# A change to a kernel

A Trainium2 kernel in raw Bass. Each change is traced through the code before it is run; then its result is given, and at the end why.

## The inputs

From the reference program:

~~~python
D_MODEL = 1024
BATCH = 1
SEQ = 512
DEPTH = 1
DN_HEADS = 4
DN_HEAD_DIM = 128
DN_WIDTH = DN_HEADS * DN_HEAD_DIM
DN_CONV = 5
DN_CHUNK = 64
N_DIR = 2
SWA_Q_HEADS = 8
SWA_KV_HEADS = 2
SWA_HEAD_DIM = 64
SWA_WIDTH = SWA_Q_HEADS * SWA_HEAD_DIM
SWA_KV_WIDTH = SWA_KV_HEADS * SWA_HEAD_DIM
WINDOW = 128
BLOCK = 128
ROPE_THETA = 10000.0
EPS = 1e-6
MIX_WIDTH = DN_WIDTH + SWA_WIDTH
SPLITS = (DN_WIDTH, DN_WIDTH, DN_WIDTH, DN_WIDTH, N_DIR * DN_HEADS, N_DIR * DN_HEADS,
          SWA_WIDTH, SWA_KV_WIDTH, SWA_KV_WIDTH, SWA_WIDTH)
IN_WIDTH = 4 * DN_WIDTH + 2 * N_DIR * DN_HEADS + 2 * SWA_WIDTH + 2 * SWA_KV_WIDTH
MIX_WIDTH_2 = D_MODEL
ATT_WIDTH = MIX_WIDTH_2 // 2
GMLP_WIDTH = MIX_WIDTH_2 - ATT_WIDTH
ATT_HEAD_DIM = 64
N_ATT_HEADS = ATT_WIDTH // ATT_HEAD_DIM
N_GMLP_GROUPS = 8
GMLP_GROUP_DIM = GMLP_WIDTH // N_GMLP_GROUPS
CHUNK = 128
Q_BLOCK = 128
D_FF = 2816
CONV_WIDTH = 3
Q_END = ATT_WIDTH
K_END = 2 * ATT_WIDTH
V_END = 3 * ATT_WIDTH
def setup_inputs(seed=0):
    out = dict(first_inputs(seed))
    for name, value in second_inputs(seed + 1).items():
        if name != "x":
            out[name + "_2"] = value
    return out
def setup_inputs(seed=0):
    import zlib
    import numpy as np
    out = dict(_drawn_inputs(seed))
    spreads = {}
    factors = {'norm_w': 3.627,
     'dn_out_norm_w': 5.81,
     'swa_q_norm_w': 8.0,
     'swa_k_norm_w': 8.0,
     'swa_sinks': 8.0,
     'norm_mix_g_2': 3.922,
     'gmlp_norm_g_2': 31.745,
     'norm_ffn_g_2': 13.064,
     'conv_b_2': 27.709,
     'norm_final_g_2': 21.596,
     'b_spatial_2': 4.2,
     'b_forget_2': 3.957}
    for name, (base, spread) in spreads.items():
        noise = np.random.default_rng([zlib.crc32(name.encode()), seed]).standard_normal(out[name].shape)
        drawn = base * np.exp(spread * noise) if base else spread * noise
        out[name] = __import__('jax').numpy.asarray(drawn.astype(out[name].dtype))
    for name, factor in factors.items():
        out[name] = (out[name] * factor).astype(out[name].dtype)
    return out
~~~

## The kernel

This version passes the check below. Parts that the changes do not touch are left out, as marked.

~~~python
import math
import numpy as np
import concourse.bass as bass
from concourse import mybir
F32 = mybir.dt.float32
F32R = mybir.dt.float32r
BF16 = mybir.dt.bfloat16
ALU = mybir.AluOpType
ACT = mybir.ActivationFunctionType
AX = mybir.AxisListType
KB = 1024
BASE = 16512
# ... lines 13 to 114 left out
    def at(self, key):
        return self.sem, self.value.get(key, 1)
# ... lines 117 to 119 left out
    def wait_ge(self, sem, value):
        if self.seen.get(sem.name, 0) < value:
            self.seen[sem.name] = value
            self.e.wait_ge(sem, value)
class Ring:
    def __init__(self, emptied, held, at):
        self.emptied, self.held, self.at = emptied, held, at
# ... lines 127 to 134 left out
        self.at[key] = (b, self.emptied[b])
# ... lines 136 to 140 left out
def program(nc, x, xt, wflat, cfd, ppd, prd, wsd, tbd, out):
    psum = [nc.alloc_psum_tensor(f"bank{i}", [128, 512], F32) for i in range(8)]
# ... lines 143 to 226 left out
        at = dict(zip(("XZ", "DD", "MR", "DT"), at))
# ... lines 228 to 272 left out
    P2 = [zb(f"p2{i}", [128, 512 - 128 * i], F32, (125, 127, 128.5, 129.5)[i]) for i in range(4)]
# ... lines 274 to 316 left out
    fa_p, fa_a, fa_v, fa_g, fa_l = mark("fa_p"), mark("fa_a"), mark("fa_v"), mark("fa_g"), mark("fa_l")
# ... lines 318 to 332 left out
    hs = lambda t_, h: t_[:, h * 128:(h + 1) * 128]
# ... lines 334 to 346 left out
    do = lambda *a: ORDER.append(a)
# ... lines 348 to 591 left out
    while step(gs):
        pass
    do("kd_first", 1)
    emptied[4], emptied[5], emptied[6], emptied[7] = (swa_a, ("pt", 31)), (swa_v, ("mx", 31)), (swa_a, ("pt", 30)), (swa_v, ("o", 3))
# ... lines 596 to 669 left out
        scan_av(d, 3)
        do("scan_oq", d, 3)
        do("scan_out", d, 3)
        step(gp, 2)
    do("x_again")
    BI.over((2, 4, 0, 1))
    ga, gb = dn_post(0), dn_post(3)
    step(ga)
    step(gb)
    for tb in range(4):
        G.take(("tok", U_OUT, tb), (resid, (U_OUT, tb)), True)
    w_ahead(U_OUT + 2)
    do("tok", U_OUT, 0, "m1", SLOTM, 512)
    for g in (gp, ga):
        while step(g):
            pass
    BI.over((3, 5, 6, 7))
    w_ahead(U_OUT + 3)
    for tb in range(2):
        do("tok_b", U_OUT, 1, "m1", SLOTM, 512, tb)
    for tb in (1, 2):
        split("m1", tb, 0)
    while step(gb):
        pass
    for tb in (2, 3):
        do("tok_b", U_OUT, 1, "m1", SLOTM, 512, tb)
    do("b2_load")
    split("m1", 0, 0)
    w_ahead(U_OUT + 4)
    for tb in (1, 2, 0, 3):
        if tb == 0:
            split("m1", 3, 0)
        do("tok_b", U_OUT, 2, "m1", SLOTM, 512, tb)
    w_ahead(U_OUT + 5)
    do("tok", U_OUT, 3, "m1", SLOTM, 512)
    for tb in range(4):
        G.let_go(("tok", U_OUT, tb))
    def late(which, tb):
        split(which, tb, 0)
        split(which, tb, 1)
    def out_last(i, u0, src, which, ks):
        for tb in range(4):
            G.take(("tok", u0, tb), (resid, (u0, tb)), True)
        w_ahead(u0 + 2)
        do("last0", u0, src, ks)
        w_ahead(u0 + 3)
        for tb in range(4):
            if i == 2 and tb == 3:
                late(which, 1)
            do("last", u0, tb, src, ks)
            if tb == 3:
                w_ahead(u0 + 5)
            if tb:
                do("scale", i, tb - 1)
            do("resid", u0, tb, 1)
            G.let_go(("tok", u0, tb))
            if tb == 2 or tb == 3 and i == 1:
                late(which, tb - 2)
            do("stat", i, tb)
            if tb == 1:
                w_ahead(u0 + 4)
# ... lines 731 to 737 stand in the diff
    do("tok_a", U_V2, 0, "n1", SLOT0, 512)
    late("n1", 2)
    do("tok_a", U_V2, 1, "n1", SLOT0, 512)
    late("n1", 3)
    w_ahead(U_V2 + 3)
    for tb in (2, 3):
        for i in range(2):
            do("tok_b", U_V2, i, "n1", SLOT0, 512, tb)
    for i in (2, 3):
        w_ahead(U_V2 + i + 2)
        do("tok", U_V2, i, "n1", SLOT0, 512)
    for tb in range(4):
        G.let_go(("tok", U_V2, tb))
    w_ahead(U_F + 2)
    G.take(("ch", U_F), (fg_v, "lf0"))
    do("narrow", "n1")
    do("forget")
    def gmlp():
        do("gm_w")
        for n in range(6):
            if n < 4:
                do("gm_sq", n)
            if n > 1:
                do("gm_sum", n - 2)
            yield
        for n in range(4):
            do("gm_gain", n)
            yield
        do("gm_root")
        yield
        do("gm_rec")
        for n in range(4):
            do("gm_norm", n)
            if n % 2:
                yield
    def gm_units():
        for g in range(8):
            if g % 2 == 0:
                G.take(("gm", g), (gm_v, ("m", g + 1)))
            else:
                BANK[("gm", g)] = (BANK[("gm", g - 1)][0], None)
            do("gm", g)
            yield
    FA_S, FA_T, FA_O = (4, 5), 6, 7
    turn_bank = lambda n: FA_S[n % 2] if n > 29 else FA_T
    gg = gmlp()
    def qk_units(j):
        for what in range(2):
            u = U_QK2[j] + what
            w_ahead(u + 2)
            G.take(("ch", u), (qk_lo, ("k" if what else "q", j)))
            for part in range(4):
                do("ch_part", u, "n1", part)
                if part == 3:
                    do("qk2", j, what)
                    if what:
                        do("twice", j)
                        if j:
                            do("c_rows", j)
                yield
    def tok_parts(u0, name):
        for tb in range(4):
            G.take(("tok", u0, tb), (proj, (name, tb)))
        for i in range(4):
            w_ahead(u0 + i + 2)
            for tb in range(4):
                do("tok_b", u0, i, "n1", SLOT0, 512, tb)
                if i == 3 and u0 == U_VG:
                    do("gelu", u0, tb)
                yield
    for n, _ in enumerate(in_turn(qk_units(0), qk_units(1))):
# ... lines 809 to 814 stand in the diff
        if n == 9:
            do("q_again", 0)
            do("q_again", 1)
            do("c_rows", 0)
        if n == 11:
            G.over((0, 1, 2, 3))
        if n == 13:
            for b in FA_S + (FA_T, FA_O):
                BANK[("fa", b)] = (b, emptied[b])
            assert BANK[("ch", U_QK2[1] + 1)][0] not in FA_S + (FA_T, FA_O)
            do("fa_s", 0)
    pace = {n: 2 for n in range(7)}
    pace.update({7: 4, 8: 1, 9: 2, 10: 1, 11: 1, 12: 1})
    pace.update({13: 1, 14: 1, 15: 2})
    pace.update({n: 1 for n in range(16, 36)})
    sides = in_turn(tok_parts(U_VG, "vg"), qk_units(2), qk_units(3), tok_parts(U_U2, "u2"))
    for n in range(36):
        if 0 < n < 32:
            do("fa_s", n)
        if n > 6 and n % 4 == 3:
            do("fa_o", n // 4 - 1)
        if 3 <= n < 35:
            do("fa_t", n - 3)
        if n < 32:
            do("fa_exp", n)
        if 1 <= n < 33:
            do("fa_norm", n - 1)
        if 8 <= n < 28 and n % 2 == 0 or n > 32:
            step(gg)
        if 4 <= n < 28 and n % 4 == 0:
            do("q_again", n // 4 + 1)
        step(sides, pace.get(n, 0))
        if n == 33:
            do("gain", 2)
        if n in (28, 30, 32):
            do("fa_split", n // 2 - 14)
        if n in (29, 31, 33):
            do("fa_low", n // 2 - 14)
    assert not step(sides)
    for tb in range(4):
        do("gelu", U_U2, tb)
    while step(gg):
        pass
    emptied[4], emptied[5], emptied[6], emptied[7] = (fa_v, ("pt", 30)), (fa_v, ("pt", 31)), (fa_v, ("pt", 29)), (fa_v, ("o", 7))
    G.over((4, 5, 0, 1))
    for tb in range(4):
        G.take(("tok", U_OUT2, tb), (resid, (U_OUT2, tb)), True)
    G.over((2, 3, 6, 7))
    gg = gm_units()
    for i in range(4):
        w_ahead(U_OUT2 + i + 2)
        if i == 1:
            do("fa_split", 3)
            do("fa_last")
            while step(gg):
                pass
        if i == 2:
            for tb in range(4):
                split("m2", tb, 1)
        do("tok", U_OUT2, i, "m2", SLOT0, 512)
    for tb in range(4):
        G.let_go(("tok", U_OUT2, tb))
    G.over(range(8))
    out_last(2, U_OUT2 + 4, "m2", "n2", SLOT0)
    do("gain", 3)
    up_by = lambda u: (ffn_v, ((u - U_UP) // 2, (u - U_UP) % 2, 1))
    w_ahead(U_UP + 1)
    for u in (U_UP, U_UP + 1):
        G.take(("ch", u), up_by(u), True)
    do("pair", 0, U_UP)
    late("n2", 2)
    late("n2", 3)
    do("pair", 0, U_UP + 1)
    for u in (U_UP, U_UP + 1):
        do("pair", 1, u)
    w_ahead(U_UP + 3)
    for u in (U_UP, U_UP + 1):
        G.let_go(("ch", u))
    for j in range(1, 22):
        for half in range(2):
            u = U_UP + 2 * j + half
            w_ahead(u + 2)
            G.take(("ch", u), up_by(u))
            do("ch", u, "n2", 1)
            if half == 0:
                do("up_post", j - 1)
        if j >= 20:
            do("a_prep", j - 20)
    do("up_post", 21)
    for i in range(8):
        G.take(("down", i), None)
    for k in range(18):
        w_ahead(U_DOWN + k + 2)
        if k + 2 < 22:
            do("a_prep", k + 2)
        do("down", k)
    do("a_prep", 20)
    w_ahead(NU - 2)
    do("a_prep", 21)
    w_ahead(NU - 1)
    for tb in range(4):
        do("down_last", tb)
        do("finish", tb)
    do("end")
    def x_at(X, which, tb, half):
        slot = slot_of[which]
        a, d_ = slot[half * 4], slot[half * 4 + 2]
        ts = slice(tb * 128, (tb + 1) * 128)
        if slot[half * 4 + 3] == a + 3:
            return X[:, a:a + 4, ts]
        return X[:].rearrange("p (a b) n -> p a b n", b=2)[:, a // 2:d_ // 2 + 1:(d_ - a) // 2, :, ts]
    def x_from(b, which):
        if which == "m1":
            return psum[b][:, :].rearrange("p (a b n) -> p a b n", a=2, b=2)
        return psum[b][:, :].rearrange("p (k n) -> p k n", k=4)
    def pt_at(tile, qb):
# ... lines 931 to 937 stand in the diff
    unit0 = wflat[0:128 * 1024].rearrange("(p n) -> p n", p=128)
    def sync_engine(e):
        on = On(e)
        def load(u):
            on.wait_ge(*w_lo.at(u - NS)) if u >= NS else None
            if U_OUT <= u < U_OUT + NS:
                on.wait_ge(*swa_p.at(("s", 31)))
            src = wflat[starts[u]:starts[u] + 128 * widths[u]].rearrange("(p n) -> p n", p=128)
            e.dma_start(RAW[u % NS][:, 0:widths[u]], src).then_inc(s_w[u % NS], 16)
        def load_xt(k):
            e.dma_start(XT[:, k, :], xt[k * 128:(k + 1) * 128, :]).then_inc(s_xt[k], 16)
        def load_x(tb):
            e.dma_start(H[:, tb, :], xv[:, tb, :]).then_inc(s_x[tb], 16)
        def load_gain(name):
            a, w = PR[name]
            e.dma_start(GAIN[:], prd[a:a + w].partition_broadcast(128)).then_inc(s_gain, 16)
        def begin():
            load_xt(0)
            e.dma_start(RAW[0][:, 512:1024], unit0[:, 512:1024]).then_inc(s_w[0], 16)
            load_xt(1)
            load(1)
            load_xt(2)
            load_xt(3)
            on.wait_ge(s_xt[1], 16)
            for k in range(4, 8):
                load_xt(k)
            load(2)
            on.wait_ge(s_xt[5], 16)
            load(3)
            for tb in range(4):
                load_x(tb)
            e.dma_start(PT_[:, 8:NPP], ppd[:, 8:NPP]).then_inc(s_params, 16)
            e.dma_start(CT[:, 128:NCF], cfd[:, 128:NCF]).then_inc(s_const, 16)
            e.dma_start(RT[:], prd[0:NPR].partition_broadcast(128)).then_inc(s_params, 16)
        def x_again():
            for d in range(2):
                on.wait_ge(*scan_p.at(("av", d, 3)))
                on.wait_ge(*scan_v.at(("s", d, 2)))
            e.dma_start(H[:], xv).then_inc(s_xagain, 16)
        def b2_load():
            for cb in range(4):
                on.wait_ge(*inv_v.at(("t", cb, 1)))
            on.wait_ge(s_gain, 16)
            load_gain("norm_mix_g_2")
            on.wait_ge(*rope_v.at("ko"))
            for cb in range(4):
                on.wait_ge(*dn_v.at(("mix", cb)))
            on.wait_ge(*swa_g.at(3))
            e.dma_start(WS[:], wsd).then_inc(s_b2, 16)
            e.dma_start(TB[:], tbd).then_inc(s_b2, 16)
        def twice(j):
            if j > 1:
                on.wait_ge(*fa_p.at(("s", 8 * (j - 2) + 7)))
            X = KH2[j % 2]
            on.wait_ge(*qk_hi.at(("k", j, 1)))
            e.dma_start(X[64:128, 0, :].bitcast(F32), X[0:64, 0, :].bitcast(F32)).then_inc(s_twice[j % 2], 16)
            e.dma_start(X[0:64, 1, :].bitcast(F32), X[64:128, 1, :].bitcast(F32)).then_inc(s_twice[j % 2], 16)
        def c_rows(j):
            if j > 1:
                on.wait_ge(*fa_p.at(("s", 8 * (j - 2) + 7)))
            on.wait_ge(*fg_v.at("zero"))
# ... lines 999 to 1003 left out
        def q_again(h):
            i, half = h % 2, slice(64, 128) if h % 2 else slice(0, 64)
            if h > 1:
                on.wait_ge(*fa_p.at(("s", 4 * h - 5)))
# ... lines 1008 to 1010 left out
        def gain(i):
            on.wait_ge(*norm_v.at(("xs", i - 1, 3)))
            if i == 2:
                on.wait_ge(*fa_p.at(("s", 31)))
# ... lines 1015 to 1023 left out
    def pool_engine(e):
        on = On(e)
# ... lines 1026 to 1117 left out
        def fa_norm(n):
            qb, h = 3 - n % 4, n // 4
            p = P2[n % 4][:]
            on.wait_ge(*fa_v.at(("r", n)))
# ... lines 1122 to 1147 left out
    def scalar_engine(e):
        on = On(e)
# ... lines 1150 to 1327 left out
        def swa_t(n):
# ... lines 1329 to 1332 left out
            act(PMT[n % 2][:, 0:nk], psum[SWA_T[n % 2]][:, 0:nk], ACT.Copy, swa_a.up(("pt", n)))
        def kd_first(d):
# ... lines 1335 to 1338 left out
            for h in range(4):
                act(hs(SCAN[d]["KD"], h), hs(KT[:, cb, :], h), ACT.Copy, scan_a.up(("kd", d) if h == 3 else ("kd", d, h)),
# ... lines 1341 to 1343 left out
            on.wait_ge(*scan_p.at(("vn", d, r)))
            if r == 0:
                on.wait_ge(*inv_v.at(("t", 0, 1)))
                on.wait_ge(*swa_p.at(("s", 31)))
            act(SCAN[d]["VN"][:], psum[b][:, :], ACT.Copy, scan_a.up(("vn", d, r)))
        def scan_av(d, r):
            if r == 0:
                b, _ = BANK[("av", d, r)]
                on.wait_ge(*scan_p.at(("av", d, r)))
                on.wait_ge(*inv_v.at(("t", 3, 1)))
                act(O[:, chunk(d, r), :], psum[b][:, :], ACT.Copy, scan_a.up(("o0", d, r)))
        def scan_oq(d, r):
            if o_first(d, r):
                cb = chunk(d, r)
                b, _ = BANK[("qs", d, r)]
                on.wait_ge(*scan_p.at(("qs", d, r)))
                for h in range(4):
                    act(hs(O[:, cb, :], h), hs(psum[b], h), ACT.Copy, scan_a.up(("oq", d, r) if h == 3 else ("oq", d, r, h)),
                        scale=EG[:, d, cb, h:h + 1])
        def dn_sq(cb):
            on.wait_ge(*scan_v.at(o_last(cb)))
            for h in range(4):
                act(OT[:, h * 128:(h + 1) * 128], O[:, cb, h * 128:(h + 1) * 128], ACT.Square, dn_a.up(("sq", cb, h)),
                    accum_out=RO[:, cb, h:h + 1])
            on.wait_ge(*dn_a.at(("sq", cb, 3)))
            act(RO[:, cb, :], RO[:, cb, :], ACT.Sqrt, dn_a.up(("rms", cb)), bias=eps, scale=1.0 / 128)
        def forget():
            b, _ = BANK[("ch", U_F)]
            on.wait_ge(*dense.at((U_F, 0)))
            act(LG[:], psum[b][32:40, :], ACT.Copy, fg_a.up("low"))
            on.wait_ge(*fg_v.at("abs"))
            act(LG[:], LG[:], ACT.Exp, fg_a.up("exp"), scale=-1.0)
            on.wait_ge(*fg_a.at("exp"))
            act(LG[:], LG[:], ACT.Ln, fg_a.up("ln"), bias=1.0)
        def cum_a():
            b, _ = BANK["cum_a"]
            on.wait_ge(*fg_p.at("lt"))
            act(LT[:].rearrange("p t h -> p (t h)"), psum[b][:, 0:32], ACT.Copy, fg_a.up("lt"))
        def gelu(u0, tb):
            name, X = ("u2", U2) if u0 == U_U2 else ("vg", VG)
            b, _ = BANK[("tok", u0, tb)]
            on.wait_ge(*dense.at((u0 + 3, tb)))
            if u0 == U_U2:
                on.wait_ge(*gm_v.at(("ss", 3)))
            act(X[:, tb, :], psum[b][:, :], ACT.Gelu_apprx_tanh, proj.up((name, tb)))
        def qk2(j, what):
            u = U_QK2[j] + what
            b, _ = BANK[("ch", u)]
            on.wait_ge(*dense.at((u, 0)))
            if j > 1:
                on.wait_ge(*fa_p.at(("s", 8 * (j - 2) + 7)))
            X, name = ((QS, "q"), (KH2, "k"))[what]
            for i, half in ((0, slice(0, 64)), (1, slice(64, 128))):
                act(X[j % 2][half, i, :], psum[b][half, :], ACT.Copy, qk_hi.up((name, j, i)), scale=1.0 if what else 0.125)
        def fa_exp(n):
            qb, h = 3 - n % 4, n // 4
            nk = (qb + 1) * 128
            on.wait_ge(*fa_v.at(("mx", n)))
            if n > 3:
                on.wait_ge(*fa_p.at(("t", n - 4)))
            act(P2[n % 4][:], psum[FA_S[n % 2]][:, 0:nk], ACT.Exp, fa_a.up(("p", n)), bias=MX2[:, qb, h:h + 1],
                accum_out=DN2[:, qb, h:h + 1])
        def fa_t(n):
            qb, h = 3 - n % 4, n // 4
            on.wait_ge(*fa_p.at(("t", n)))
            if n == 0:
                on.wait_ge(*fg_v.at("lo"))
            elif n % 4 == 0:
                on.wait_ge(*fa_p.at(("o", h - 1)))
            act(pt_at(PTH, qb), pt_from(n), ACT.Copy, fa_a.up(("pt", n)))
        def fa_o_(h):
            lo = slice(0, 64) if h % 2 else slice(64, 128)
            to = slice(64, 128) if h % 2 else slice(0, 64)
            on.wait_ge(*fa_p.at(("o", h)))
            act(ATT[to, h // 2, :], psum[FA_O][lo, :], ACT.Copy, fa_a.up(("o", h)))
        def fa_split(j):
            on.wait_ge(*fa_v.at(("o", 2 * j + 1)))
            on.wait_ge(*dense.at((U_U2 + 1, 3)))
            act(XH[:, j, :], ATT[:, j, :], ACT.Copy, x_hi.up(("m2", j)))
        def gm_root():
            on.wait_ge(*gm_v.at(("ss", 3)))
            act(VSS[:], VSS[:], ACT.Sqrt, gm_a.up("root"), bias=eps, scale=1.0 / 64)
        def up_post(j):
            for half, T_, c in ((0, TA, j), (1, TGG, 22 + j)):
                u = U_UP + 2 * j + half
                b, _ = BANK[("ch", u)]
                on.wait_ge(*dense.at((u, 0)))
                if j == 0:
                    on.wait_ge(*x_lo.at(("n2", 3, 1)))
                elif j > 1:
                    on.wait_ge(*ffn_v.at(("ac", j - 2)))
                act(T_[j % 2][:], psum[b][:, :], ACT.Identity, ffn_a.up((j, half)), scale=pp("conv_w_2", 88 + c), bias=pp("conv_b_2", c))
            on.wait_ge(*ffn_v.at((j, 1, 1)))
            act(TGG[j % 2][:], TGG[j % 2][:], ACT.Silu, ffn_a.up(("silu", j)))
        def a_prep(k):
            on.wait_ge(*ffn_v.at(("ac", k)))
            if k >= NA:
                on.wait_ge(*dense.at((U_DOWN + k - NA, 0)))
            else:
                on.wait_ge(*x_lo.at(("n2", 3, 1)))
            act(AH[k % NA][:], AC[:, k, :], ACT.Copy, act_hi.up(k))
        def finish(tb):
            for n in range(2):
                on.wait_ge(*fin_v.at(("h", tb, n)))
                on.wait_ge(*dense.at((U_DOWN - 1, 0)))
                act(OUT[:, tb, n * 512:(n + 1) * 512], H[:, tb, n * 512:(n + 1) * 512], ACT.Square, fin_a.up(("sq", tb, n)),
                    accum_out=SF[:, tb, n:n + 1])
            on.wait_ge(*fin_v.at(("ss", tb)))
            act(SF[:, tb, 2:3], SF[:, tb, 2:3], ACT.Sqrt, fin_a.up(("rms", tb)), bias=eps, scale=1.0 / D)
            if tb == 3:
                on.wait_ge(*fin_g.at("hg"))
                on.wait_ge(*fin_v.at(("r", 3)))
                act(OUT[:, 3, 0:512], HG[:], ACT.Copy, fin_a.up("out"), scale=SF[:, 3, 2:3])
                on.wait_ge(*fin_a.at("out"))
            else:
                on.wait_ge(*fin_v.at(("out", tb, 0)))
            e.dma_start(ov[:, tb, 0:512], OUT[:, tb, 0:512]).then_inc(s_out[0], 16)
        return dict(begin=begin, x_split=x_split, rms_row=rms_row, prep=prep, prep_half=prep_half, stat=stat, split=split, conv_copy=conv_copy, silu=silu, square=square, qsum=qsum, qexp=qexp, to_tok=to_tok,
                    gate1=gate1, gate2=gate2, rope_sq=rope_sq, rope_root=rope_root, rope_keys=rope_keys, rope_t=rope_t, tok=tok, tok_end=tok_end, z_silu=z_silu, inv_decay=inv_decay, inv_mr=inv_mr,
                    inv_x=inv_x, inv_d=inv_d, swa_e=swa_e, swa_t=swa_t, kd_first=kd_first, scan_v=scan_vn, scan_av=scan_av, scan_oq=scan_oq,
                    dn_sq=dn_sq, forget=forget, cum_a=cum_a, gelu=gelu, qk2=qk2, fa_exp=fa_exp, fa_t=fa_t, fa_o=fa_o_, fa_split=fa_split,
                    gm_root=gm_root, up_post=up_post,
                    a_prep=a_prep, finish=finish)
    def vector_engine(e):
        on = On(e)
        def tt(out_, a, b, op, up):
            return e.tensor_tensor(out_, a, b, op).then_inc(up, 1)
        def ts(out_, a, s1, s2, op0, up, *op1):
            return e.tensor_scalar(out_, a, s1, s2, op0, *op1).then_inc(up, 1)
# ... lines 1473 to 1714 left out
        def scan_ks(d, r):
# ... lines 1716 to 1720 left out
            for h in range(4):
                stt(hs(VB, h), hs(psum[b], h), col(NBEG, d, cb, h), hs(VB, h), ALU.mult, ALU.add,
                    scan_v.up(("rhs", d, r) if h == 3 else ("rhs", d, r, h)))
        def scan_s(d, r):
# ... lines 1725 to 1731 left out
            for h in range(4):
                up = scan_v.up(("s", d, r) if h == 3 else ("s", d, r, h))
                if r:
                    stt(hs(W["S"], h), hs(W["S"], h), col(EL, d, cb, h), hs(psum[b], h), ALU.mult, ALU.add, up)
                else:
                    e.tensor_copy(hs(W["S"], h), hs(psum[b], h)).then_inc(up, 1)
        def scan_oq(d, r):
# ... lines 1739 to 1745 left out
            for h in range(4):
                stt(hs(o, h), hs(psum[b], h), col(EG, d, cb, h), hs(o, h), ALU.mult, ALU.add,
# ... lines 1748 to 1778 left out
                    on.wait_ge(*proj.at(("v2h", tb)))
                    tt(v4[:, :, 0, 64:128], p4[:, :, 0], v4[:, :, 0, 0:64].bitcast(F32), ALU.subtract, v_lo.up((tb, 0)))
                    tt(v4[:, :, 1, 0:64], p4[:, :, 1], v4[:, :, 1, 64:128].bitcast(F32), ALU.subtract, v_lo.up((tb, 1)))
        def resid_(u0, tb, n):
            add_h(u0, tb, n, (u0 + 3, tb))
        def fa_const():
            on.wait_ge(*norm_v.at(("xs", 1, 3)))
            flat = lambda ap: ap.rearrange("p (k n) -> p k n", n=128)
            none = lambda n: M3[0:n, 128:256].unsqueeze(1).broadcast_to([n, 4, 128])
            ts(flat(KL2[0][0:64, 1, :]), none(64), 0.0, None, ALU.add, fg_v.up("zero0"))
            ts(flat(KL2[1][0:64, 1, :]), none(64), 0.0, None, ALU.add, fg_v.up("zero"))
            ts(flat(Q2[0:64, 1, :]), none(64), 0.0, None, ALU.add, fg_v.up("q2zero"))
            ts(flat(Q2[64:66, 0, :]), M3[64:66, 128:256].unsqueeze(1).broadcast_to([2, 4, 128]), -1.0, None, ALU.add, fg_v.up("ones0"))
            on.wait_ge(*fg_v.at("q2zero"))
            ts(flat(Q2[0:2, 1, :]), none(2), -1.0, None, ALU.add, fg_v.up("ones"))
        def forget():
            b, _ = BANK[("ch", U_F)]
            on.wait_ge(*dense.at((U_F, 0)))
            on.wait_ge(*fg_a.at("low"))
            stt(LF[:], psum[b][0:8, :], pp("b_forget_2", 0, 1, 8), LG[:], ALU.add, ALU.add, fg_v.up("lf0"))
            on.wait_ge(*fg_v.at("lf0"))
            stt(LG[:], LF[:], -1.0, LF[:], ALU.mult, ALU.max, fg_v.up("abs"))
            on.wait_ge(*fg_v.at("abs"))
            ts(LF[:], LF[:], 0.0, None, ALU.min, fg_v.up("neg"))
            on.wait_ge(*fg_v.at("neg"))
            on.wait_ge(*fg_a.at("ln"))
            tt(LF[:], LF[:], LG[:], ALU.subtract, fg_v.up("lf"))
        def cum_b():
            b, _ = BANK["cum_b"]
            hi, lo = CR[0:8, :], CR[32:40, :]
            on.wait_ge(*fg_p.at("c"))
            e.tensor_copy(LF[:], psum[b][0:8, :]).then_inc(fg_v.up("c"), 1)
            on.wait_ge(*fg_v.at("c"))
            e.tensor_copy(hi, LF[:]).then_inc(fg_v.up("hi"), 1)
            on.wait_ge(*fg_v.at("hi"))
            tt(lo, LF[:], hi.bitcast(F32), ALU.subtract, fg_v.up("lo"))
        def qk2(j, what):
            b, _ = BANK[("ch", U_QK2[j] + what)]
            top, bot = psum[b][0:64, :], psum[b][64:128, :]
            if j > 1:
                on.wait_ge(*fa_p.at(("s", 8 * (j - 2) + 7)))
            if what == 0:
                q = QS[j % 2]
                on.wait_ge(*qk_hi.at(("q", j, 0)))
                stt(q[64:128, 0, :], top, 0.125, q[0:64, 0, :].bitcast(F32), ALU.mult, ALU.subtract, qk_lo.up(("q", j, 0)))
                on.wait_ge(*qk_hi.at(("q", j, 1)))
                stt(q[0:64, 1, :], bot, 0.125, q[64:128, 1, :].bitcast(F32), ALU.mult, ALU.subtract, qk_lo.up(("q", j)))
            else:
                k, l = KH2[j % 2], KL2[j % 2]
                on.wait_ge(*qk_hi.at(("k", j, 0)))
                tt(l[0:64, 0, :], top, k[0:64, 0, :].bitcast(F32), ALU.subtract, qk_lo.up(("k", j, 0)))
                on.wait_ge(*qk_hi.at(("k", j, 1)))
                tt(l[64:128, 1, :], bot, k[64:128, 1, :].bitcast(F32), ALU.subtract, qk_lo.up(("k", j)))
        def fa_s(n):
            qb, h = 3 - n % 4, n // 4
            on.wait_ge(*fa_p.at(("s", n)))
            e.tensor_reduce(MX2[:, qb, h:h + 1], psum[FA_S[n % 2]][:, 0:(qb + 1) * 128], AX.X, ALU.max, negate=True).then_inc(
                fa_v.up(("mx", n)), 1)
        def fa_norm(n):
            d = DN2[:, 3 - n % 4, n // 4:n // 4 + 1]
            on.wait_ge(*fa_a.at(("p", n)))
            e.reciprocal(d, d).then_inc(fa_v.up(("r", n)), 1)
        def fa_t(n):
            qb = 3 - n % 4
            on.wait_ge(*fa_a.at(("pt", n)))
            if n % 4 == 0 and n:
                on.wait_ge(*fa_p.at(("o", n // 4 - 1)))
            tt(pt_at(PTL, qb), pt_from(n), pt_at(PTH, qb).bitcast(F32), ALU.subtract, fa_v.up(("pt", n)))
        def fa_o_(h):
            to = slice(64, 128) if h % 2 else slice(0, 64)
            a = ATT[to, h // 2, :]
            on.wait_ge(*fa_a.at(("o", h)))
            tt(a, psum[FA_O][to, :], a, ALU.add, fa_v.up(("o", h)))
        def fa_last():
            on.wait_ge(*x_hi.at(("m2", 3)))
            tt(XL[:, 3, :], ATT[:, 3, :], XH[:, 3, :].bitcast(F32), ALU.subtract, x_lo.up(("m2", 3)))
        def gm_sum(n):
            on.wait_ge(*gm_g.at(("sq", n)))
            e.tensor_reduce(VSS[:, n, :], VSQ[n % 2][:].rearrange("p (g n) -> p g n", g=8), AX.X, ALU.add).then_inc(gm_v.up(("ss", n)), 1)
        def gm_rec():
            on.wait_ge(*gm_a.at("root"))
            e.reciprocal(VSS[:], VSS[:]).then_inc(gm_v.up("r"), 1)
        def gm_norm(tb):
            v8 = VG[:, tb, :].rearrange("p (g n) -> p g n", g=8)
            on.wait_ge(*gm_v.at("r"))
            on.wait_ge(*gm_g.at(("gain", tb)))
            tt(v8, v8, VSS[:, tb, :].unsqueeze(2).broadcast_to([128, 8, 64]), ALU.mult, gm_v.up(("vg", tb)))
        def gm(g):
            b, _ = BANK[("gm", g)]
            o = psum[b][:, (g % 2) * 256:(g % 2) * 256 + 256]
            on.wait_ge(*gm_p.at(g | 1))
            on.wait_ge(*proj.at(("u2", 3)))
            u = U2[:, :, g * 64:(g + 1) * 64]
            stt(u, o.rearrange("p (t n) -> p t n", t=4), pp("b_spatial_2", g), u, ALU.add, ALU.mult, gm_v.up(("m", g)))
        def up_post(j):
            for half, T_, c in ((0, TA, j), (1, TGG, 22 + j)):
                b, _ = BANK[("ch", U_UP + 2 * j + half)]
                dst = T_[j % 2]
                on.wait_ge(*ffn_a.at((j, half)))
                for i in range(2):
                    sh = 2 - i
                    if i:
                        on.wait_ge(*ffn_v.at((j, half, 0)))
                    stt(dst[:, sh:T], psum[b][:, 0:T - sh], pp("conv_w_2", i * 44 + c), dst[:, sh:T], ALU.mult, ALU.add,
                        ffn_v.up((j, half, i)))
            on.wait_ge(*ffn_a.at(("silu", j)))
            tt(AC[:, j, :], TA[j % 2][:], TGG[j % 2][:], ALU.mult, ffn_v.up(("ac", j)))
        def a_prep(k):
            on.wait_ge(*act_hi.at(k))
            tt(AL[k % NA][:], AC[:, k, :], AH[k % NA][:].bitcast(F32), ALU.subtract, act_lo.up(k))
        def finish(tb):
            for n in range(2):
                b, _ = BANK[("down", 2 * tb + n)]
                hv = H[:, tb, n * 512:(n + 1) * 512]
                on.wait_ge(*dense.at((NU - 1, 2 * tb + n)))
                tt(hv, hv, psum[b][:, :], ALU.add, fin_v.up(("h", tb, n)))
            rr = SF[:, tb, 2:3]
            on.wait_ge(*fin_a.at(("sq", tb, 1)))
            tt(rr, SF[:, tb, 0:1], SF[:, tb, 1:2], ALU.add, fin_v.up(("ss", tb)))
            on.wait_ge(*fin_a.at(("rms", tb)))
            e.reciprocal(rr, rr).then_inc(fin_v.up(("r", tb)), 1)
            on.wait_ge(*fin_v.at(("r", tb)))
            on.wait_ge(s_gain, 64)
            for n in range(tb // 3, 2):
                c = slice(n * 512, (n + 1) * 512)
                stt(OUT[:, tb, c], H[:, tb, c], rr, GAIN[:, c], ALU.mult, ALU.mult, fin_v.up(("out", tb, n)))
        return dict(begin=begin, x_split=x_split, conv_rms=conv_rms, scale=scale, split=split, masks=masks, conv=conv, qexp=qexp, gate_dt=gate_dt, gate_beta=gate_beta, gate2=gate2, rope_tables=rope_tables, rope_sq=rope_sq,
                    rope_root=rope_root, rope=rope, rope_keys=rope_keys, rope_k=rope_k, rope_t=rope_t, inv_decay=inv_decay, inv_mb=inv_mb, inv_q=inv_q, inv_m=inv_m,
                    inv_mt=inv_mt, inv_x=inv_x, inv_d=inv_d, inv_x7=inv_x7, inv_t=inv_t, swa_s=swa_s, swa_o=swa_o,
                    scan_ks=scan_ks, scan_s=scan_s, scan_oq=scan_oq, scan_out=scan_out, dn_mul=dn_mul, tok=tok, resid=resid_, fa_const=fa_const, forget=forget, cum_b=cum_b, qk2=qk2, fa_s=fa_s,
                    fa_norm=fa_norm, fa_t=fa_t, fa_o=fa_o_, fa_last=fa_last, gm_sum=gm_sum, gm_rec=gm_rec, gm_norm=gm_norm, gm=gm, up_post=up_post, a_prep=a_prep,
                    finish=finish)
    def tensor_engine(e):
        on = On(e)
# ... lines 1913 to 1918 left out
        def tr(o, in_):
            return e.transpose(o, in_, cf("ident")[0:in_.shape[0], 0:in_.shape[0]])
# ... lines 1921 to 1925 left out
        def split(which, tb, half):
# ... lines 1927 to 1932 left out
            for i in range(4):
                k = i if which == "m2" else half * 4 + i
                t = tr(hs(p, i), src[:, tb, k * 128:(k + 1) * 128])
            t.then_inc(turned.up((which, tb, half)), 1)
        def rms_row():
# ... lines 1938 to 1940 left out
            for tb in range(4):
                t = tr(hs(p, tb), RS[0][:, tb:tb + 1].broadcast_to([128, 128]))
# ... lines 1943 to 2043 left out
        def to_tok(what, cb):
# ... lines 2045 to 2049 left out
            for h in range(4):
                t = tr(hs(p, h), (VC[:, h, cb * 128:(cb + 1) * 128] if what == "v" else QK[:, 4 + h, cb * 128:(cb + 1) * 128]))
# ... lines 2052 to 2059 left out
        def rope_t(i):
            p = bank(("rope", i))
            for tb in range(4):
                on.wait_ge(*rope_v.at("ko" if i == 4 else ("qo", tb)))
                t = tr(hs(p, tb), SWR[:, tb, 0:128] if i == 4 else SWR[:, tb, 128 + i * 128:256 + i * 128])
            t.then_inc(rope_p.up(i), 1)
        sub = lambda t_, h: t_[:, h * 128:(h + 1) * 128]
        def inv_decay(cb, d):
# ... lines 2068 to 2070 left out
            for h in range(4):
                t = tr(hs(p, h), GC[:, d, cb, h:h + 1].broadcast_to([128, 128]))
            t.then_inc(inv_p.up(("gc", cb, d)), 1)
        def inv_k(cb):
# ... lines 2075 to 2077 left out
            for h in range(4):
                t = mm(hs(p, h), QK[:, 4 + h, cs], QK[:, 4 + h, cs], True, True)
            t.then_inc(inv_p.up(("k", cb)), 1)
        def inv_q(cb):
            cs = slice(cb * 128, (cb + 1) * 128)
            p = bank(("inv", cb, "q"))
            for h in range(4):
                t = mm(hs(p, h), QK[:, 4 + h, cs], QK[:, h, cs], True, True)
            t.then_inc(inv_p.up(("q", cb)), 1)
        def inv_mt(cb):
            p = bank(("inv", cb, "mt"))
            on.wait_ge(*inv_g.at(("m", cb)))
            for h in range(4):
                t = tr(hs(p, h), raw(cb)[:, h * 128:(h + 1) * 128])
# ... lines 2092 to 2113 left out
        def inv_x7(cb):
            W = WORK[cb]
            for d in range(2):
# ... lines 2117 to 2119 left out
                for h in range(4):
                    t = mm(hs(p, h), MP[cb][:, d, h * 128:(h + 1) * 128], sub(W["DT"][:, upper(d)], h).bitcast(F32), True, True)
# ... lines 2122 to 2144 left out
        def swa_t(n):
            nk = swa_keys(n // 8)[1]
            p = psum[SWA_T[n % 2]]
            if n > 1:
                on.wait_ge(*swa_a.at(("pt", n - 2)))
# ... lines 2150 to 2152 left out
            for k in range(nk // 128):
                t = tr(hs(p, k), hs(PM[n % 2], k))
            t.then_inc(swa_p.up(("t", n)), 1)
        def swa_o(n):
# ... lines 2157 to 2162 left out
            elif h == 0:
                on.wait_ge(*swa_v.at(("o", qb - 1)))
            on.wait_ge(*swa_a.at(("pt", n)))
            kn = nk // 128
            values = SV[:].rearrange("p k n -> p (k n)")
            for k in range(kn):
                at = (k0 + k) * 128 + h // 4 * 64
                w = min(128, 512 - at, 512 - h * 64)
                t = mm(p[:, h * 64:h * 64 + w], hs(PMT[n % 2], k), values[:, at:at + w], k == 0, k == kn - 1, True)
            t.then_inc(swa_p.up(("o", n)), 1)
        def scan_ks(d, r):
# ... lines 2174 to 2176 left out
            for h in range(4):
                t = mm(hs(p, h), QK[:, 4 + h, cs], hs(SCAN[d]["S"], h), True, True)
            t.then_inc(scan_p.up(("ks", d, r)), 1)
        def scan_qs(d, r):
            cs = slice(chunk(d, r) * 128, (chunk(d, r) + 1) * 128)
            p = bank(("qs", d, r))
            for h in range(4):
                t = mm(hs(p, h), QK[:, h, cs], hs(SCAN[d]["S"], h), True, True)
            t.then_inc(scan_p.up(("qs", d, r)), 1)
        def scan_vn(d, r):
            cb = chunk(d, r)
            p = bank(("vn", d, r))
            on.wait_ge(*inv_v.at(("t", cb, d)))
            on.wait_ge(*(scan_v.at(("rhs", d, r)) if r else scan_g.at(("vb", d, 0))))
            for h in range(4):
                t = mm(hs(p, h), MP[cb][:, d, h * 128:(h + 1) * 128], hs(SCAN[d]["VB"], h), True, True)
            t.then_inc(scan_p.up(("vn", d, r)), 1)
        def scan_s(d, r):
            p = bank(("s", d, r))
            on.wait_ge(*(scan_g.at(("kd", d, r)) if r else scan_a.at(("kd", d))))
            on.wait_ge(*scan_a.at(("vn", d, r)))
            for h in range(4):
                t = mm(hs(p, h), hs(SCAN[d]["KD"], h), hs(SCAN[d]["VN"], h), True, True)
            t.then_inc(scan_p.up(("s", d, r)), 1)
        def scan_av(d, r):
            cb = chunk(d, r)
            p = bank(("av", d, r))
            on.wait_ge(*scan_a.at(("vn", d, r)))
            on.wait_ge(*inv_g.at(("a", cb, d)))
            for h in range(4):
                t = mm(hs(p, h), AT[cb][:, d, h * 128:(h + 1) * 128], hs(SCAN[d]["VN"], h), True, True)
            t.then_inc(scan_p.up(("av", d, r)), 1)
        def cum_a():
            p = bank("cum_a")
            on.wait_ge(*fg_v.at("lf"))
            for tb in range(4):
                t = tr(p[:, tb * 8:(tb + 1) * 8], LF[:, tb * 128:(tb + 1) * 128])
            t.then_inc(fg_p.up("lt"), 1)
        def cum_b():
            p = bank("cum_b")
            on.wait_ge(*fg_a.at("lt"))
            on.wait_ge(s_b2, 32)
            for tb in range(4):
                n0 = tb * 128
                t = mm(p[0:8, n0:512], LT[:, tb, :], TB[:, 384:896 - n0], tb == 0, True, tb > 0)
            t.then_inc(fg_p.up("c"), 1)
        def fa_s(n):
            qb, h = 3 - n % 4, n // 4
            nk = (qb + 1) * 128
            j, i = h // 2 % 2, h % 2
            p = psum[FA_S[n % 2]]
            if n < 2:
                bank(("fa", FA_S[n]))
                on.wait_ge(*const_set.at("id"))
            else:
                on.wait_ge(*fa_a.at(("p", n - 2)))
            on.wait_ge(*qk_lo.at(("q", h // 2)))
            on.wait_ge(*qk_lo.at(("k", h // 2)))
            on.wait_ge(s_twice[j], 32 * (h // 4 + 1))
            on.wait_ge(s_rows[j], 64 * (h // 4 + 1))
            on.wait_ge(s_q2[i], 16 * (h // 2 + 1))
            qs = slice(qb * 128, (qb + 1) * 128)
            rows = slice(0, 66) if i == 0 else slice(0, 128)
            mm(p[:, 0:nk], QS[j][:, i, qs], KH2[j][:, i, 0:nk], True, False)
            mm(p[:, 0:nk], Q2[rows, i, qs], KL2[j][rows, i, 0:nk], False, True)
            mm(p[:, nk - 128:nk], IDb[:], NUb[:], False, True, True).then_inc(fa_p.up(("s", n)), 1)
        def fa_t(n):
            p = psum[turn_bank(n)]
# ... lines 2245 to 2256 stand in the diff
            if h == 0:
                bank(("fa", FA_O))
                on.wait_ge(*v_lo.at((3, 1)))
            else:
                on.wait_ge(*fa_v.at(("o", h - 1)))
            on.wait_ge(*fa_v.at(("pt", 4 * h + 3)))
            hi, lo = (t_[:].rearrange("p k n -> p (k n)") for t_ in (PTH, PTL))
            for k in range(4):
                c = slice(k * 512, k * 512 + (4 - k) * 128)
                mm(p[:, k * 128:512], VV[:, k, h, :], hi[:, c], k == 0, False, k > 0)
                t = mm(p[:, k * 128:512], VV[:, k, h, :], lo[:, c], False, True, k > 0)
            t.then_inc(fa_p.up(("o", h)), 1)
        def gm(g):
            p = bank(("gm", g))
            o = p[:, (g % 2) * 256:(g % 2) * 256 + 256]
            on.wait_ge(*gm_v.at(("vg", 3)))
            on.wait_ge(*gm_g.at(("w", 1)))
            t = mm(o, WS[:, g, :], VG[:, :, g * 64:(g + 1) * 64], True, True)
            if g % 2:
                t.then_inc(gm_p.up(g), 1)
        def down_mm(k, i):
            tb, n = i // 2, i % 2
            u = U_DOWN + k
            tsl = slice(tb * 128, (tb + 1) * 128)
            c = slice(n * 512, (n + 1) * 512)
            p = bank(("down", i)) if k == 0 else psum[BANK[("down", i)][0]]
            on.wait_ge(*w_lo.at(u))
            on.wait_ge(*act_lo.at(k))
            return mm3(p[:, :], AH[k % NA][:, tsl], AL[k % NA][:, tsl], WH[u % NS][:, c], WL[u % NS][:, c], k == 0, k == 21)
        def down(k):
            for i in range(8):
                t = down_mm(k, i)
            t.then_inc(dense.up((U_DOWN + k, 0)), 1)
        def down_last(tb):
            if tb == 0:
                for n in range(2):
                    for k in range(18, 21):
                        down_mm(k, n)
            for n in range(2):
                for k in range(18 if tb else 21, 22):
                    t = down_mm(k, 2 * tb + n)
                t.then_inc(dense.up((NU - 1, 2 * tb + n)), 1)
        return dict(begin=begin, split=split, ch=ch, narrow=narrow, ch_part=ch_part, tok=tok, tok_first=tok_first, tok_a=tok_a, tok_b=tok_b, last0=last0, last=last, pair=pair, qsum=qsum, to_tok=to_tok,
                    gate2=gate2, rope_t=rope_t, inv_decay=inv_decay, inv_k=inv_k, inv_q=inv_q, inv_mt=inv_mt, inv_x=inv_x, rms_row=rms_row,
                    inv_d=inv_d, inv_x7=inv_x7, inv_t=inv_t, swa_s=swa_s, swa_t=swa_t, swa_o=swa_o, scan_ks=scan_ks, scan_qs=scan_qs, scan_v=scan_vn,
                    scan_s=scan_s, scan_av=scan_av, cum_a=cum_a, cum_b=cum_b, fa_s=fa_s, fa_t=fa_t, fa_o=fa_o_, gm=gm, down=down, down_last=down_last)
    engines = (tensor_engine, scalar_engine, vector_engine, pool_engine, sync_engine)
    def run(engine, e):
        steps = engine(e)
        for name, *a in ORDER:
            if name in steps:
                steps[name](*a)
    for engine in engines:
        run(engine, Dry())
    for m in marks:
        m.n = 0
    with nc.Block() as block:
        @block.sync
        def _(e):
            run(sync_engine, e)
        @block.scalar
# ... lines 2318 to 2332 left out
        at, w = PP[name]
# ... lines 2334 to 2358 left out
~~~

## The check

Each version is built for the chip and then run in the instruction-level simulator with its race detector on. The run must end, and the outputs must be finite and agree with the reference within bounds. A version can fail by a data race, a semaphore race, a deadlock, NaN or inf, wrong values, a read of memory that it has not written, or a refusal by the build. The simulator fills memory that was never written with NaN and refuses most reads of bytes that still belong to an earlier tile.

## Change 1, to the kernel above

~~~diff
--- before.py
+++ after.py
@@ -731,7 +731,6 @@
         do("scale", i, 3)
     G.over(range(8))
     out_last(1, U_OUT + 4, "m1", "n1", SLOTM)
-    do("fa_const")
     for tb in range(4):
         G.take(("tok", U_V2, tb), (v_lo, (tb, 1)), True)
     w_ahead(U_V2 + 2)
@@ -809,6 +808,8 @@
         if n == 3:
             G.take("cum_a", (fg_a, "lt"))
             do("cum_a")
+        if n == 5:
+            do("fa_const")
         if n == 7:
             G.take("cum_b", (fg_v, "c"))
             do("cum_b")
@@ -931,7 +932,8 @@
         return tile[:, 0:qb + 1, qb * 128:(qb + 1) * 128] if qb < 3 else tile[:, 1:5, 0:128]
     def pt_from(n):
         qb = 3 - n % 4
-        return psum[turn_bank(n)][:, 0:(qb + 1) * 128].rearrange("p (k n) -> p k n", n=128)
+        at = 0 if qb else 384
+        return psum[turn_bank(n)][:, at:at + (qb + 1) * 128].rearrange("p (k n) -> p k n", n=128)
     def swa_keys(qb):
         k0, k1 = max(qb - 1, 0), min(qb + 1, 3)
         return k0, (k1 - k0 + 1) * 128
@@ -2245,12 +2247,12 @@
             if n > 29:
                 on.wait_ge(*fa_a.at(("p", n)))
             elif n:
-                on.wait_ge(*fa_v.at(("pt", n - 1)))
+                on.wait_ge(*fa_v.at(("pt", n - 2 if n % 4 == 3 else n - 1)))
             else:
                 bank(("fa", FA_T))
             on.wait_ge(*fa_g.at(n))
             for k in range(4 - n % 4):
-                t = tr(hs(p, k), hs(P2[n % 4], k))
+                t = tr(hs(p, k if n % 4 < 3 else 3), hs(P2[n % 4], k))
             t.then_inc(fa_p.up(("t", n)), 1)
         def fa_o_(h):
             p = psum[FA_O]
~~~

### Trace

1. Hunks in order.
- H1 removes `do("fa_const")` after `out_last(1, ...)`: five VectorE writes to `KL2[0]`, `KL2[1]`, `Q2`, and marks `fg_v` "zero0", "zero", "q2zero", "ones0", "ones".
- H2 reinserts it at `n == 5` of the `qk_units(0), qk_units(1)` loop, between `cum_a` and `cum_b`.
- H3: `pt_from(n)` reads columns 384:512 of `psum[turn_bank(n)]` when `qb == 0`, instead of 0:128.
- H4: TensorE `fa_t` waits on `fa_v ("pt", n - 2)` instead of `("pt", n - 1)` when `n % 4 == 3`, and sends that trip's single transpose to `hs(p, 3)`.

2. H3 against H4, indices. With `qb = 3 - n % 4`, the transposes of n=0 fill 0:512, n=1 0:384, n=2 0:256, n=3 now 384:512. `pt_from(3)` has `at = 384`, width 128: columns 384:512, inside `[128, 512]`, shape (128, 1, 128), matching `pt_at` = `tile[:, 0:1, 0:128]`. n=31 gives the same columns in bank `FA_S[1]` = 5. Writer and readers agree, and operands keep their engines and memories.

3. H4, which bank and which readers. `turn_bank(n)` is `FA_T` = 6 for n ≤ 29. Readers of trip n: ScalarE `act(pt_at(PTH, qb), pt_from(n), ACT.Copy, fa_a.up(("pt", n)))` after `fa_p ("t", n)`, then VectorE `tt(pt_at(PTL, qb), pt_from(n), ...)` after `fa_a ("pt", n)`, which raises `fa_v ("pt", n)`.
- n=1: waits ("pt", 0); n=2: waits ("pt", 1), unchanged.
- n=3: waits ("pt", 1), the value already met at n=2. Nothing here waits for the readers of trip 2.
- n=4: waits ("pt", 3); VectorE raises it after ("pt", 2) in its own queue, so the bank is free.
- n=15 waits ("pt", 13); n=27 waits ("pt", 25): same gap.
- n=31 takes the `n > 29` branch, unchanged.
Trips 3, 7, ..., 27 write bank 6, columns 384:512, all 128 partitions, while trip n−1 reads bank 6, columns 0:256, all 128 partitions.

4. Does another wait order transpose 3 after the readers of trip 2? The other wait is `on.wait_ge(*fa_g.at(n))`. Loop index m runs `fa_s m`, `fa_t m-3`, `fa_exp m`, `fa_norm m-1`.
- GpSimd `fa_norm(3)` waits `fa_v ("r", 3)`. VectorE order: m=4 `fa_s 4`, `fa_t 1`, `fa_norm 3`; m=5 `fa_s 5`, `fa_t 2`. ("r", 3) is raised before VectorE's `fa_t 2`.
- ("r", 3) waits `fa_a ("p", 3)`, from m=3, long before ScalarE's `fa_t 2` at m=5.
- TensorE at m=6 runs `fa_s 6` first, which waits `fa_a ("p", 4)`. ScalarE order: m=4 `fa_t 1`, `fa_exp 4`; m=5 `fa_t 2`, `fa_exp 5`. ("p", 4) precedes ScalarE's `fa_t 2`.
- `step(sides, 2)` at m=5 gives `tok_b` matmuls of `U_VG`, whose weight and bank waits are in left-out lines.
For n=7 (m=10): `fa_s 10` waits ("p", 8), raised at m=8, while both `fa_t 6` readers sit at m=9. `fa_o` runs at m = 7, 11, ..., so `fa_o 0` waits ("pt", 3) only. No printed wait reaches the readers of trip n−1.

5. Do disjoint columns make it safe? The Trainium skill, "PSUM — Partial Sum Buffer", states that a TensorE write and a ScalarE or VectorE read on one bank and quadrant collide even at disjoint columns, and that PSUM must be guarded by bank and quadrant, not by address. Both accesses cover all four quadrants of bank 6. This is an unordered bank conflict, first at n=3, and again at six later trips.

6. H1 and H2, readers of the constants. `c_rows(j)` waits `on.wait_ge(*fg_v.at("zero"))`; `c_rows 1` comes at the end of `qk_units(1)` and `c_rows 0` at n=9, both after n=5 in either interleaving. `q_again 0/1` come at n=9; their waits are in lines 1008 to 1010, left out. TensorE `fa_s` reads `Q2[rows, i, qs]` and `KL2[j]` after `qk_lo ("k", h // 2)`. For h=0 that mark comes at n=7 if the units are chained, n=14 if alternated, so it follows `fa_const` on VectorE.

7. H2, neighbours and cycles. `fa_const` waits `norm_v ("xs", 1, 3)`, raised in `out_last(1, ...)`, and its own "q2zero"; neither depends on later work. `qk2` writes `l[0:64, 0, :]` and `l[64:128, 1, :]`, disjoint from `KL2[..][0:64, 1, :]`. Mark values are rebuilt by the `Dry()` run, so `fg_v` "lf" shifts consistently. Whether `M3[:, 128:256]` is overwritten before n=5 lies in left-out allocation lines.

8. Weighing. The move of `fa_const` shows no fault in the printed lines, and the column change is consistent. The relaxed wait leaves TensorE's transpose at n=3 unordered against ScalarE's and VectorE's reads of bank 6 from trip 2, on every schedule as far as semaphores go. The forecast is a race report on PSUM bank 6 at `fa_t(3)`.

Verdict before the run: it fails with a data race (chance of passing: 12 in 100).

### Result

The version failed with a data race.

~~~text
PsumBankConflict: PSUM bank conflict (core 0): Activation READ(bank6) and the earlier PE WRITE(bank6) both use PSUM bank 6, partitions 0-31, and nothing orders them: the earlier instruction is PE instruction #2109 and engine Activation is only synchronized with PE instructions through #2093.
Prior Instruction I-6550 :  PE Matmult wait:S[fa_g]>=4 out=[dt.float32@bank6_set+384:[[512, 128], [1, 128]]] in=[dt.float32@consts_61_set:[[2304, 128], [1, 128]], dt.float32@p23_245_set:[[128, 128], [1, 128]]] start_tensor_calc=True stop_tensor_calc=True is_transpose=True tile_size=(128, 128) tile_position=(0, 0)  update:S[fa_p]++1
Current Instruction I-1433 : ACT Activation wait:S[fa_p]>=9 out=[dt.float32r@pth_240_set+128:[[1920, 128], [384, 2], [1, 128]]] in=[dt.float32@bank6_set:[[512, 128], [1, 256]], 0, 1, 0] func=ActivationFunctionType.Copy  update:S[fa_a]++1
~~~

## Trying a fix

Steps 3 to 5 found this: PE #2109 is `fa_t(3)` writing `bank6_set+384`; the Activation read is trip 2, `fa_p>=9`. The wait on `n - 2` orders nothing there. Trips 3 to 27 get `("pt", n - 1)` again, which covers both readers.

~~~diff
--- before.py
+++ after.py
@@ -2248,5 +2248,5 @@
                 on.wait_ge(*fa_a.at(("p", n)))
             elif n:
-                on.wait_ge(*fa_v.at(("pt", n - 2 if n % 4 == 3 else n - 1)))
+                on.wait_ge(*fa_v.at(("pt", n - 1)))
             else:
                 bank(("fa", FA_T))
~~~

VectorE raises `("pt", n - 1)` after ScalarE's copy and its own subtraction, so each transpose into bank 6 follows both reads of the trip before. The wait adds no cycle, because trip n - 1 never needs trip n. The new columns and the later `fa_const` stay. The remaining risk is that `M3` or the tiles written by `fa_const` share bytes with something in left-out lines, which could show as wrong values; a pass is likely. Chance of passing: 85 in 100.

The patched version passed the check.

The run confirms that ordering trips 3, 7, ..., 27 after both readers of the trip before removes the conflict, and the check found no second fault behind it; the patched version was not run on a chip. The patch cures the fault. It gives up the relaxed wait, and with it the overlap of these transposes with the readers of trip n - 1. The move to columns 384:512 stays but no longer serves that overlap; the later `fa_const` stays.

## Why change 1 failed

The Trainium skill, "PSUM — Partial Sum Buffer", gives the deciding rule: a TensorE write and another engine's read on one bank and quadrant at the same time collide even at disjoint columns. Before the change, the wait on VectorE's mark of trip n - 1 protected the bank, since VectorE raises it only after ScalarE's copy.

On a chip (not run), by that page, an overlap would raise `PSUM_COLLISION` and likely give the reader wrong data.

The trace in hindsight. Steps 3 and 5 decided it, and both hold. Step 4 left the waits of the `tok_b` matmuls to left-out lines; the result shows that they do not order the write of trip 3 against ScalarE's read of trip 2. The report names trip 3 only, so the six later trips of step 5 rest on the printed waits. Steps 6 and 7 rested on left-out lines for `q_again` and `M3`; the patched version keeps `fa_const` at `n == 5` and passes, which settles those doubts for the simulator.

To carry over. When a change relaxes a wait because a PSUM access moves to other columns, check that every read or write of that bank and quadrant by another engine is still ordered against it. Other columns of the same bank are no substitute for that order.
